# A change to a kernel

A Trainium2 kernel in Tile. Each change is traced through the code before it is run; then its result is given, and at the end why.

## The reference

~~~python
import jax, jax.numpy as jnp
from jax import lax
import numpy as np
D_MODEL = 1024
BATCH = 1
SEQ = 2048
DEPTH = 1
GRID_W = 64
HEAD_DIM = 64
A_HEADS = D_MODEL // (2 * HEAD_DIM)
A_KV_HEADS = A_HEADS // 4
A_WINDOW = 128
A_BLOCK = 128
B_HEADS = D_MODEL // (2 * HEAD_DIM)
B_KH_MAX = 8
B_KW = 16
D_FF = 4 * D_MODEL
EPS = 1e-6
A_WIDTH = A_HEADS * HEAD_DIM
A_KV_WIDTH = A_KV_HEADS * HEAD_DIM
B_WIDTH = B_HEADS * HEAD_DIM
IN_WIDTH = A_WIDTH + 2 * A_KV_WIDTH + 3 * B_WIDTH + 2 * D_MODEL
kernel_name = "hybrid_window_gqa_natten_gated_encoder"
def rms_norm(x, g):
    xf = x.astype(jnp.float32)
    var = jnp.mean(xf * xf, axis=-1, keepdims=True)
    return (xf * lax.rsqrt(var + EPS)).astype(x.dtype) * g
def alibi_slopes(n):
    return 2.0 ** (-8.0 * jnp.arange(1, n + 1, dtype=jnp.float32) / n)
def windowed_gqa(q, k, v, sink):
    b, s, _, d = q.shape
    nb = s // A_BLOCK
    grp = A_HEADS // A_KV_HEADS
    qb = q.reshape(b, nb, A_BLOCK, A_KV_HEADS, grp, d)
    pad = ((0, 0), (A_BLOCK, A_BLOCK), (0, 0), (0, 0))
    kp = jnp.pad(k, pad)
    vp = jnp.pad(v, pad)
    slopes = alibi_slopes(A_HEADS).reshape(A_KV_HEADS, grp)
    sink_f = sink.astype(jnp.float32).reshape(A_KV_HEADS, grp)
    scale = d ** -0.5
    def block(i):
        qi = qb[:, i]
        ki = lax.dynamic_slice_in_dim(kp, i * A_BLOCK, 3 * A_BLOCK, axis=1)
        vi = lax.dynamic_slice_in_dim(vp, i * A_BLOCK, 3 * A_BLOCK, axis=1)
        q_pos = i * A_BLOCK + jnp.arange(A_BLOCK)
        k_pos = (i - 1) * A_BLOCK + jnp.arange(3 * A_BLOCK)
        dist = jnp.abs(q_pos[:, None] - k_pos[None, :])
        valid = (dist <= A_WINDOW) & (k_pos[None, :] >= 0) & (k_pos[None, :] < s)
        sc = jnp.einsum('bqkgd,bskd->bkgqs', qi, ki).astype(jnp.float32) * scale
        sc = sc - slopes[:, :, None, None] * dist.astype(jnp.float32)
        sc = jnp.where(valid, sc, -jnp.inf)
        sink_col = jnp.broadcast_to(sink_f[None, :, :, None, None], sc.shape[:-1] + (1,))
        p = jax.nn.softmax(jnp.concatenate([sc, sink_col], axis=-1), axis=-1)[..., :-1]
        return jnp.einsum('bkgqs,bskd->bqkgd', p.astype(v.dtype), vi)
    out = lax.map(block, jnp.arange(nb))
    return jnp.moveaxis(out, 0, 1).reshape(b, s, A_WIDTH)
def neighborhood_attn(q, k, v, rpb):
    b, s, h, d = q.shape
    rows = s // GRID_W
    kh = min(B_KH_MAX, rows)
    qg = q.reshape(b, rows, GRID_W, h, d)
    kg = k.reshape(b, rows, GRID_W, h, d)
    vg = v.reshape(b, rows, GRID_W, h, d)
    cols = jnp.arange(GRID_W)
    col_start = jnp.clip(cols - B_KW // 2, 0, GRID_W - B_KW)
    col_idx = col_start[:, None] + jnp.arange(B_KW)[None, :]
    dc = col_idx - cols[:, None] + (B_KW - 1)
    rpb_f = rpb.astype(jnp.float32)
    scale = d ** -0.5
    def row(r):
        r0 = jnp.clip(r - kh // 2, 0, rows - kh)
        kr = lax.dynamic_slice_in_dim(kg, r0, kh, axis=1)
        vr = lax.dynamic_slice_in_dim(vg, r0, kh, axis=1)
        kn = kr[:, :, col_idx]
        vn = vr[:, :, col_idx]
        qr = lax.dynamic_index_in_dim(qg, r, axis=1, keepdims=False)
        sc = jnp.einsum('bchd,brckhd->bhcrk', qr, kn).astype(jnp.float32) * scale
        dr = r0 + jnp.arange(kh) - r + (B_KH_MAX - 1)
        bias = rpb_f[:, dr[:, None, None], dc[None, :, :]]
        sc = sc + jnp.transpose(bias, (0, 2, 1, 3))[None]
        p = jax.nn.softmax(sc.reshape(b, h, GRID_W, kh * B_KW), axis=-1)
        p = p.reshape(b, h, GRID_W, kh, B_KW).astype(v.dtype)
        return jnp.einsum('bhcrk,brckhd->bchd', p, vn)
    out = lax.map(row, jnp.arange(rows))
    return jnp.moveaxis(out, 0, 1).reshape(b, s, B_WIDTH)
def setup_inputs(seed: int = 0) -> dict:
    key = jax.random.key(seed)
    ks = jax.random.split(key, 14)
    f32 = jnp.float32
    def nrm(k, shape, scale):
        return jax.random.normal(k, shape, f32) * scale
    return {
        "x": nrm(ks[0], (BATCH, SEQ, D_MODEL), 1.0),
        "norm_mix": 1.0 + nrm(ks[1], (DEPTH, D_MODEL), 0.02),
        "w_in": nrm(ks[2], (DEPTH, D_MODEL, IN_WIDTH), D_MODEL ** -0.5),
        "b_gate": nrm(ks[3], (DEPTH, 2 * D_MODEL), 0.01),
        "sink": nrm(ks[4], (DEPTH, A_HEADS), 0.5),
        "rpb": nrm(ks[5], (DEPTH, B_HEADS, 2 * B_KH_MAX - 1, 2 * B_KW - 1), 0.1),
        "w_proj_a": nrm(ks[6], (DEPTH, A_WIDTH, D_MODEL), A_WIDTH ** -0.5),
        "w_proj_b": nrm(ks[7], (DEPTH, B_WIDTH, D_MODEL), B_WIDTH ** -0.5),
        "w_out": nrm(ks[8], (DEPTH, D_MODEL, D_MODEL), D_MODEL ** -0.5),
        "norm_mlp": 1.0 + nrm(ks[9], (DEPTH, D_MODEL), 0.02),
        "w_up": nrm(ks[10], (DEPTH, D_MODEL, D_FF), D_MODEL ** -0.5),
        "w_down": nrm(ks[11], (DEPTH, D_FF, D_MODEL), D_FF ** -0.5),
        "norm_final": 1.0 + nrm(ks[12], (D_MODEL,), 0.02),
    }
def reference(x, norm_mix, w_in, b_gate, sink, rpb, w_proj_a, w_proj_b, w_out,
              norm_mlp, w_up, w_down, norm_final):
    b, s, _ = x.shape
    sizes = [A_WIDTH, A_KV_WIDTH, A_KV_WIDTH, B_WIDTH, B_WIDTH, B_WIDTH, D_MODEL, D_MODEL]
    offsets = [int(o) for o in np.cumsum(sizes)[:-1]]
    for l in range(DEPTH):
        h = rms_norm(x, norm_mix[l])
        z = h @ w_in[l]
        q_a, k_a, v_a, q_b, k_b, v_b, g_a, g_b = jnp.split(z, offsets, axis=-1)
        y_a = windowed_gqa(q_a.reshape(b, s, A_HEADS, HEAD_DIM),
                           k_a.reshape(b, s, A_KV_HEADS, HEAD_DIM),
                           v_a.reshape(b, s, A_KV_HEADS, HEAD_DIM), sink[l])
        y_b = neighborhood_attn(q_b.reshape(b, s, B_HEADS, HEAD_DIM),
                                k_b.reshape(b, s, B_HEADS, HEAD_DIM),
                                v_b.reshape(b, s, B_HEADS, HEAD_DIM), rpb[l])
        gates = jax.nn.sigmoid((jnp.concatenate([g_a, g_b], axis=-1) + b_gate[l])
                               .astype(jnp.float32)).astype(x.dtype)
        merged = (gates[..., :D_MODEL] * (y_a @ w_proj_a[l])
                  + gates[..., D_MODEL:] * (y_b @ w_proj_b[l]))
        x = x + merged @ w_out[l]
        h2 = rms_norm(x, norm_mlp[l])
        x = x + jnp.square(jax.nn.relu(h2 @ w_up[l])) @ w_down[l]
    return rms_norm(x, norm_final)
_drawn_inputs = setup_inputs
def setup_inputs(seed=0):
    import zlib
    import numpy as np
    out = dict(_drawn_inputs(seed))
    spreads = {}
    factors = {'norm_mix': 8.0,
     'b_gate': 39.19,
     'sink': 8.0,
     'rpb': 6.998,
     'norm_mlp': 9.203,
     'norm_final': 8.252}
    for name, (base, spread) in spreads.items():
        noise = np.random.default_rng([zlib.crc32(name.encode()), seed]).standard_normal(out[name].shape)
        drawn = base * np.exp(spread * noise) if base else spread * noise
        out[name] = __import__('jax').numpy.asarray(drawn.astype(out[name].dtype))
    for name, factor in factors.items():
        out[name] = (out[name] * factor).astype(out[name].dtype)
    return out
~~~

## The kernel

This version passes the check below. Parts that the changes do not touch are left out, as marked.

~~~python
# ... lines 1 to 4 stand in the diff
from concourse.masks import make_identity
from concourse._compat import with_exitstack
F32 = mybir.dt.float32
F32R = mybir.dt.float32r
AF = mybir.ActivationFunctionType
ALU = mybir.AluOpType
PSUM = bass.MemoryType.PSUM
DRAM = bass.MemoryType.DRAM
D = 1024
S = 2048
HD = 64
AH = 8
BH = 8
FF = 4096
EPS = 1e-6
P = 128
KC = D // P
NB = 4
BT = 512
ROWS = 32
GW = 64
NEG = -1.0e30
O_QA, O_KA, O_VA, O_QB, O_KB, O_VB, O_GA, O_GB = 0, 512, 640, 768, 1280, 1792, 2304, 3328
B_R0 = [0, 4, 12, 20]
B_NR = [12, 16, 16, 12]
B_C0 = [0, 8, 24, 40]
B_W = [24, 32, 32, 24]
B_USE = [(0, 1), (0, 2), (0, 2), (1, 2), (1, 2), (2, 2), (2, 2), (3, 1)]
T_ROWS = 26
T_RO = 12
T_COFF = [8, 8, 8, 15]
T_W = [24, 32, 32, 24]
JT = [0, 1, 1, 2]
IT = [0, 1, 1, 2]
def bias_layout():
    off, at = {}, 0
    start = []
    for j in (0, 1, 3):
        start.append(at)
        for i in (0, 1, 3):
            off[(JT[j], IT[i])] = at - start[-1]
            at += B_NR[i] * B_W[j]
        start.append(at)
    return off, start, at
def host_constants():
    import numpy as np
# ... lines 51 to 54 left out
    off, start, total = bias_layout()
    mb = np.zeros((128, total), np.float32)
    at = 0
    for j in (0, 1, 3):
        for i in (0, 1, 3):
# ... lines 60 to 62 left out
            kc = B_C0[j] + np.arange(B_W[j])
            rs = np.clip(r - 4, 0, ROWS - 8)
            cs = np.clip(c - 8, 0, GW - 16)
            okr = (kr[None] >= rs[:, None]) & (kr[None] < rs[:, None] + 8)
            okc = (kc[None] >= cs[:, None]) & (kc[None] < cs[:, None] + 16)
            ok = okr[:, None, :, None] & okc[None, :, None, :]
            n = B_NR[i] * B_W[j]
            mb[:, at : at + n] = np.where(ok.reshape(128, n), np.float32(0), np.float32(NEG))
            at += n
    return da, mb
@with_exitstack
def encoder_layer(ctx, tc, x, norm_mix, w_in, b_gate, sink, rpb, w_pa, w_pb, w_out,
                  norm_mlp, w_up, w_down, norm_final, dist_a, mask_b, out):
    nc = tc.nc
    V, A, G, PE, SY = nc.vector, nc.scalar, nc.gpsimd, nc.tensor, nc.sync
    def pool(name, side=None, space=None, stack=None):
        kw = {"reuse_waits": "tile"} if space is not DRAM else {}
        if side:
            kw["side"] = side
        if space:
            kw["space"] = space
        return (stack or ctx).enter_context(tc.tile_pool(name=name, bufs=1, **kw))
    cp = pool("cp", side="left")
    wp = pool("wp", side="right")
    dp = pool("dp", space=DRAM)
    pp = pool("pp", space=PSUM)
    n_ps = [0]
    def psum(tag, bufs):
        n_ps[0] += 1
        return pp.tile([P, 512], F32, tag=tag, bufs=bufs, name=f"{tag}_{n_ps[0]}")
    n_t = [0]
    def T(pl, shape, dt, tag, bufs):
        n_t[0] += 1
        return pl.tile(shape, dt, tag=tag, bufs=bufs, name=f"{tag}_{n_t[0]}")
    ident = cp.tile([P, P], F32, name="ident")
    make_identity(nc, ident)
    g_mix = cp.tile([P, KC], F32, name="g_mix")
# ... lines 100 to 107 stand in the diff
    def bcast(ap1d, n):
        return bass.AP(ap1d.tensor, ap1d.offset, [[0, P], [1, n]])
    qs_a = [dp.tile([2, P, S], F32, name=f"qs_a{t}") for t in range(4)]
    qs_b = [dp.tile([2, P, S], F32, name=f"qs_b{t}") for t in range(4)]
# ... lines 112 to 118 stand in the diff
    x2d = [dp.tile([BT, D], F32, name=f"x2d{b}") for b in range(NB)]
    tabs = [dp.tile([BH, T_ROWS * w], F32, name=f"tab{n}") for n, w in enumerate((24, 32, 24))]
    pending = []
    def put(dst, src):
        pending.append((dst, src))
    def flush(keep=0):
        while len(pending) > keep:
            A.dma_start(*pending.pop(0))
# ... lines 127 to 139 stand in the diff
        return w[:, c : c + n]
    def mm3(ps, lh, ll, rh, rl, first, last):
        PE.matmul(ps, lh, rh, start=first, stop=False)
        PE.matmul(ps, lh, rl, start=False, stop=False)
        PE.matmul(ps, ll, rh, start=False, stop=last)
    def feature_tile(ps, hl, pages):
        hi, lo = pages
# ... lines 147 to 179 stand in the diff
                                   op0=ALU.mult, op1=ALU.subtract)
    def pages_of(pl, tag, bufs):
        return ([T(pl, [P, 4, BT], F32R, tag, bufs) for _ in range(2)],
                [T(pl, [P, 4, BT], F32R, tag, bufs) for _ in range(2)])
    s_h1 = ExitStack()
    s_h0 = ExitStack()
    s_x = ExitStack()
# ... lines 187 to 207 stand in the diff
            feature_tile(ps, hl, hp[b])
            th = T(wp, [P, BT], F32, "z", 2)
            tl = T(pl, [P, BT], F32, "el", 2)
            if tiled:
                pv = ps.rearrange("p (r j c) -> p j r c", r=8, j=4)
                hv, lv, hr, lr = (flipped(t) for t in (th, tl, th.bitcast(F32R), tl.bitcast(F32R)))
                A.copy(hr, pv)
                V.tensor_tensor(out=lr, in0=pv, in1=hv, op=ALU.subtract)
            else:
                A.activation(th.bitcast(F32R), ps, AF.Copy, scale=scale)
                V.scalar_tensor_tensor(out=tl.bitcast(F32R), in0=ps, scalar=scale, in1=th,
                                       op0=ALU.mult, op1=ALU.subtract)
            flush()
            for e in range(2):
                for z, t in enumerate((th, tl)):
                    put(dst[e, z * 64 : z * 64 + 64, b * BT : (b + 1) * BT], t[e * 64 : e * 64 + 64, :])
            yield
    def v_tile(pl, col, dst):
        hl = slice_of([(cols(w_in[0], col), KC)])
        yield
        for b in range(NB):
            ps = psum("mm", 3)
            feature_tile(ps, hl, hp[b])
            vt = T(wp, [P, BT], F32, "z", 2)
            A.copy(vt, ps)
            p2 = psum("mm", 3)
            for t in range(4):
                PE.transpose(p2[:, t * P : (t + 1) * P], vt[:, t * P : (t + 1) * P], ident)
            flush()
            v2 = T(pl, [P, 4, 2, 2, 64], F32, "v2", 1)
            p2v = p2.rearrange("p (t e d) -> p t e d", t=4, e=2)
            A.copy(v2[:, :, :, 0].bitcast(F32R), p2v)
            V.tensor_tensor(out=v2[:, :, :, 1].bitcast(F32R), in0=p2v, in1=v2[:, :, :, 0], op=ALU.subtract)
            put(dst[b * BT : (b + 1) * BT].rearrange("(t p) e d -> p t (e d)", p=P),
# ... lines 242 to 248 stand in the diff
        if b + 1 < NB:
            make_h(b + 1)
        for f in first:
            next(f, None)
    for f in first:
        next(f, None)
    flush()
    s_x.close()
    s_a = ExitStack()
    ap_ = pool("ap", side="left", stack=s_a)
    rp = rpb[0]
    for n, (w, lo_rel) in enumerate(((24, -8), (32, -8), (24, -15))):
        tb = T(ap_, [BH, T_ROWS, w], F32, "v2", 1)
        G.memset(tb, 0.0)
        ncol = min(w, 15 - lo_rel + 1)
        first = 15 + lo_rel
        SY.dma_start(tb[:, T_RO - 7 : T_RO + 8, 0:ncol], rp[:, :, first : first + ncol])
        SY.dma_start(tabs[n], tb.rearrange("h r w -> h (r w)"))
    dist = T(ap_, [P, 384], F32, "dist", 1)
    SY.dma_start(dist, dist_a)
    bias_a = [None] * 2
    def make_bias_a(g):
        t = T(ap_, [P, 4, 384], F32, "biasa", 1)
# ... lines 272 to 277 stand in the diff
        n = hi - lo
        base = (i - 1) * P
        q = T(ap_, [P, 4, P], F32R, "qa", 2)
        for t in range(2):
            SY.dma_start(q[:, 2 * t : 2 * t + 2, :].bitcast(F32),
                         qs_a[2 * g + t][:, :, i * P : (i + 1) * P].rearrange("e p t -> p e t"))
        ka = T(ap_, [P, 2, 384], F32R, "ka", 2)
        SY.dma_start(ka[:, 0, lo:hi].bitcast(F32), ks_a[g, :, base + lo : base + hi])
        SY.dma_start(ka[0:64, 1, lo:hi].bitcast(F32), ks_a[g, 64:128, base + lo : base + hi])
        SY.dma_start(ka[64:128, 1, lo:hi].bitcast(F32), ks_a[g, 0:64, base + lo : base + hi])
        v = T(ap_, [P, 3, P], F32R, "va", 3)
        SY.dma_start(v[:, c0:c1, :].bitcast(F32),
                     vs_a[base + lo : base + hi, g, :].rearrange("(c p) d -> p c d", p=P))
        s = T(ap_, [P, 4, 384], F32, "sa", 3)
        st = T(ap_, [P, 5, 4], F32, "sta", 4)
        mx, nm, sm, es, ri = (st[:, k, :] for k in range(5))
        for h in range(4):
            ps = psum("s", 2)
            PE.matmul(ps[:, :n], q[:, h, :], ka[:, 0, lo:hi], start=True, stop=False)
            PE.matmul(ps[:, :n], q[:, h, :], ka[:, 1, lo:hi], start=False, stop=True)
            V.tensor_tensor_reduce(out=s[:, h, lo:hi], in0=ps[:, :n], in1=bias_a[g][:, h, lo:hi], scale=1.0,
                                   scalar=sink_t[:, 4 * g + h : 4 * g + h + 1], op0=ALU.add, op1=ALU.max,
                                   accum_out=mx[:, h : h + 1])
        V.tensor_scalar(nm, mx, -1.0, None, ALU.mult)
        V.tensor_tensor(out=es, in0=sink_t[:, 4 * g : 4 * g + 4], in1=nm, op=ALU.add)
        A.activation(es, es, AF.Exp)
        for h in range(4):
            A.activation(s[:, h, lo:hi], s[:, h, lo:hi], AF.Exp, bias=nm[:, h : h + 1], accum_out=sm[:, h : h + 1])
        V.tensor_tensor(out=sm, in0=sm, in1=es, op=ALU.add)
        V.reciprocal(ri, sm)
        for h in range(4):
            G.tensor_scalar(s[:, h, lo:hi], s[:, h, lo:hi], ri[:, h : h + 1], 1.0, ALU.mult, ALU.mult)
        yield
        po = psum("av", 1)
        for c in range(c0, c1):
            pt = psum("pt", 2)
            for h in range(4):
                PE.transpose(pt[:, h * P : (h + 1) * P], s[:, h, c * P : (c + 1) * P], ident)
            ph = T(ap_, [P, 512], F32R, "ph", 3)
            pl = T(ap_, [P, 512], F32R, "pl", 3)
# ... lines 318 to 324 stand in the diff
        flush()
        put(y_a[g].rearrange("(h d) t -> d h t", d=64)[:, :, i * P : (i + 1) * P],
            t.rearrange("d (h q) -> d h q", h=4))
    def chain(gens):
        now = None
        for g in gens:
            next(g)
            if now is not None:
# ... lines 333 to 367 stand in the diff
        for b in blocks:
            ps = psum("mm", 3)
            feature_tile(ps, hl, hp[b])
            z = T(wp, [P, BT], F32, "z", 2)
# ... lines 372 to 381 stand in the diff
    boff, bstart, btotal = bias_layout()
    masks = T(bp, [P, btotal], F32, "masks", 1)
    SY.dma_start(masks, mask_b)
    jstart = {0: bstart[0], 1: bstart[2], 2: bstart[4]}
    jlen = {0: bstart[1] - bstart[0], 1: bstart[3] - bstart[2], 2: bstart[5] - bstart[4]}
    def make_bias_b(h, jt):
        j = (0, 1, 3)[jt]
        w = B_W[j]
        t = T(bp, [P, 1280], F32, "biasb", 2)
        for i in (0, 1, 3):
            n = B_NR[i] * w
            o = boff[(jt, IT[i])]
            first = h * T_ROWS * w + (B_R0[i] - 8 * i - 7 + T_RO) * w + (B_C0[j] - 16 * j - 15 + T_COFF[j])
            src = bass.AP(tabs[jt].tensor, tabs[jt].offset + first, [[w, 8], [1, 16], [1, n]])
            SY.dma_start(t[:, o : o + n], src)
        G.tensor_tensor(out=t[:, : jlen[jt]], in0=t[:, : jlen[jt]],
                        in1=masks[:, jstart[jt] : jstart[jt] + jlen[jt]], op=ALU.add)
        return t
    def load_k(h):
        k = T(bp, [P, S], F32R, "kb", 2)
        SY.dma_start(k.bitcast(F32), ks_b[h // 2][h % 2])
        return k
    def attn_b(h, j, k, bias):
        e, t = h % 2, h // 2
        w, jt = B_W[j], JT[j]
        kp = 4 * w
        q = T(bp, [P, 2, 4, P], F32R, "qb", 3)
        qv = qs_b[t][e].rearrange("p (i j t) -> p i j t", i=4, j=4)[:, :, j, :]
        SY.dma_start(q[:, 0].bitcast(F32), qv)
        SY.dma_start(q[0:64, 1].bitcast(F32), qv[64:128])
# ... lines 412 to 421 stand in the diff
        s = []
        for i in range(4):
            n = B_NR[i] * w
            ps = psum("s", 2)
            for z in range(2):
                PE.matmul(ps[:, :n], q[:, z, i, :], kv[:, B_R0[i] : B_R0[i] + B_NR[i], B_C0[j] : B_C0[j] + w],
                          start=z == 0, stop=z == 1)
            o = boff[(jt, IT[i])]
            si = T(bp, [P, 512], F32, "sb", 10)
            V.tensor_tensor_reduce(out=si[:, :n], in0=ps[:, :n], in1=bias[:, o : o + n], scale=1.0, scalar=-3.0e38,
                                   op0=ALU.add, op1=ALU.max, accum_out=mx[:, i : i + 1])
            s.append(si)
        V.tensor_scalar(nm, mx, -1.0, None, ALU.mult)
        for i in range(4):
            n = B_NR[i] * w
            A.activation(s[i][:, :n], s[i][:, :n], AF.Exp, bias=nm[:, i : i + 1], accum_out=sm[:, i : i + 1])
        V.reciprocal(ri, sm)
        for i in range(4):
            n = B_NR[i] * w
            G.tensor_scalar(s[i][:, :n], s[i][:, :n], ri[:, i : i + 1], 1.0, ALU.mult, ALU.mult)
        yield
        flush()
        po = psum("av", 1)
        first = True
        for pair in range(4):
            pt = psum("pt", 2)
            at, pieces = 0, []
            for c in (2 * pair, 2 * pair + 1):
                i0, ni = B_USE[c]
                for i in range(i0, i0 + ni):
                    rr = (4 * c - B_R0[i]) * w
                    PE.transpose(pt[:kp, at + (i - i0) * P : at + (i - i0 + 1) * P], s[i][:, rr : rr + kp], ident)
                pieces.append((c, i0, ni, at))
                at += ni * P
            ph = T(bp, [P, 512], F32R, "phb", 3)
            pl = T(bp, [P, 512], F32R, "plb", 3)
            A.copy(ph[:kp, :at], pt[:kp, :at])
            V.tensor_tensor(out=pl[:kp, :at], in0=pt[:kp, :at], in1=ph[:kp, :at].bitcast(F32), op=ALU.subtract)
            if pair == 0:
# ... lines 461 to 470 stand in the diff
        put(y_b[t].rearrange("(e d) (i j t) -> e d i j t", e=2, i=4, j=4)[e, :, :, j, :],
            y.rearrange("d (i t) -> d i t", i=4))
    def all_b():
        for h in range(BH):
            k = load_k(h)
            for j in range(4):
                if j != 2:
                    bias = make_bias_b(h, JT[j])
                u = attn_b(h, j, k, bias)
                next(u)
                yield u
    def ahead_of(units, n):
        ready = []
        for u in units:
            ready.append(u)
            if len(ready) > n:
# ... lines 487 to 502 stand in the diff
    pwo = pool("pwo", side="left", stack=s_wo)
    wo = []
    def load_wo(n):
        raw = T(wp, [P, KC, P], F32, "raw", 2)
        rv = raw.rearrange("p k f -> p (k f)")
        SY.dma_start(rv, w_out[0][n * P : (n + 1) * P, :])
        hl = T(pwo, [P, 2, D], F32R, "wo", 8)
        A.copy(hl[:, 0], rv)
        V.tensor_tensor(out=hl[:, 1], in0=rv, in1=hl[:, 0].bitcast(F32), op=ALU.subtract)
        wo.append(hl)
# ... lines 513 to 534 stand in the diff
            hl = slice_of([(cols(w_pa[0], f * P), 4), (cols(w_pb[0], f * P), 4)])
            parts = []
            for n in range(2):
                ps = psum("mm" if n == 0 else "s", 3 if n == 0 else 2)
                for c in range(4):
                    mm3(ps, hl[:, 0, 4 * n + c, :], hl[:, 1, 4 * n + c, :], yh[n][:, c], yl[n][:, c], c == 0, c == 3)
                g = T(wp if n else p4, [P, BT], F32, "z", 2)
                SY.dma_start(g, zg[b][0][n, f * P : (f + 1) * P, :])
                A.activation(g, g, AF.Sigmoid, bias=bg[:, 8 * n + f : 8 * n + f + 1])
                V.tensor_tensor(out=g, in0=ps, in1=g, op=ALU.mult)
                parts.append(g)
            G.tensor_tensor(out=parts[0], in0=parts[0], in1=parts[1], op=ALU.add)
            A.copy(mh[:, f], parts[0])
            V.tensor_tensor(out=ml[:, f], in0=parts[0], in1=mh[:, f].bitcast(F32), op=ALU.subtract)
# ... lines 549 to 591 stand in the diff
    old = None
    for m in range(2):
        acc = []
        for grp in range(NG):
            last = grp == NG - 1
            ats, wds = [], []
            if last and m == 0:
                nxt = x2_tiles(mp, "xin", 8, 2)
                normalised(mp, nxt)
            for f in range(grp * GF, (grp + 1) * GF):
# ... lines 602 to 610 stand in the diff
                    r = T(wp, [P, BT], F32, "z", 2)
                    A.activation(r, ps, AF.Relu)
                    V.tensor_tensor(out=r, in0=r, in1=r, op=ALU.mult)
                    A.copy(at[:, 0, b * BT : (b + 1) * BT], r)
                    G.tensor_tensor(out=at[:, 1, b * BT : (b + 1) * BT], in0=r,
                                    in1=at[:, 0, b * BT : (b + 1) * BT].bitcast(F32), op=ALU.subtract)
                ats.append(at)
                wds.append(wd)
# ... lines 619 to 625 stand in the diff
                    if b == 3:
# ... lines 627 to 633 stand in the diff
                    for n in range(GF):
# ... lines 635 to 641 stand in the diff
        "norm_mlp", "w_up", "w_down", "norm_final"]
_OUTS = [((1, 2048, 1024), "float32")]
def kernel(**inputs):
    import numpy as _np
    import concourse.bacc as _bacc
    import concourse.tile as _tile
    from concourse import mybir as _mybir
    from concourse.bass_utils import run_bass_kernel_spmd as _run
    nc = _bacc.Bacc("TRN2", target_bir_lowering=False, num_devices=1, dynamic_dma_scratch_size=1024)
    arrays, args = {}, []
    named = [(n, _np.ascontiguousarray(inputs[n])) for n in _INS]
    named += list(zip(("dist_a", "mask_b"), host_constants()))
    for name, a in named:
        arrays[f"in_{name}_dram"] = a
        args.append(nc.dram_tensor(f"in_{name}_dram", a.shape, _mybir.dt.from_np(a.dtype), kind="ExternalInput").ap())
    for i, (shape, dtype) in enumerate(_OUTS):
        dt = _mybir.dt.from_np(_np.dtype(dtype))
        args.append(nc.dram_tensor(f"out_{i}_dram", shape, dt, kind="ExternalOutput").ap())
    with _tile.TileContext(nc, schedule_with_timeline_sim=True) as tc:
        encoder_layer(tc, *args)
    r = _run(nc, [arrays], core_ids=[0])
    got = tuple(r.results[0][f"out_{i}_dram"] for i in range(len(_OUTS)))
    return got[0]
~~~

## The check

Each version is built for the chip and then run in the instruction-level simulator with its race detector on. The run must end, and the outputs must be finite and agree with the reference within bounds. A version can fail by a data race, a semaphore race, a deadlock, NaN or inf, wrong values, a read of memory that it has not written, or a refusal by the build. The simulator fills memory that was never written with NaN and refuses most reads of bytes that still belong to an earlier tile. Tile gives a tile its slot at its first write; tiles of one tag take their slots in the order in which the code first writes them, while other ready work may be reordered; a deadlock over slots is found when the kernel is built.

## Change 1, to the kernel above

~~~diff
--- before.py
+++ after.py
@@ -1,4 +1,4 @@
-from contextlib import ExitStack
+from contextlib import ExitStack, nullcontext
 import concourse.bass as bass
 import concourse.tile as tile
 from concourse import mybir
@@ -100,8 +100,11 @@
     g_mlp = cp.tile([P, KC], F32, name="g_mlp")
     bg = cp.tile([P, 16], F32, name="bg")
     sink_t = cp.tile([P, AH], F32, name="sink_t")
-    half = cp.tile([P, 1], F32, name="half")
-    G.memset(half, -0.5)
+    power = cp.tile([P, 1], F32, name="power")
+    G.memset(power, -0.5)
+    warm = cp.tile([P, 1], F32, name="warm")
+    G.memset(warm, 1.0)
+    A.activation(warm, warm, AF.Square)
     def flipped(t):
         (step, n), _ = t.ap
         return bass.AP(t.tensor, t.offset + P - 1, [[step, n], [P, 4], [-16, 8], [-1, 16]])
@@ -112,7 +115,7 @@
     ks_a = dp.tile([2, P, S], F32, name="ks_a")
     ks_b = [dp.tile([2, P, S], F32, name=f"ks_b{t}") for t in range(4)]
     vs_a = dp.tile([S, 2, P], F32, name="vs_a")
-    vs_b = [dp.tile([S, 2, P], F32, name=f"vs_b{t}") for t in range(4)]
+    vs_b = dp.tile([S, BH, P], F32, name="vs_b")
     zg = [[dp.tile([2, D, BT], F32, name=f"zg{b}")] for b in range(NB)]
     y_a = [dp.tile([256, S], F32, name=f"y_a{g}") for g in range(2)]
     y_b = [dp.tile([P, S], F32, name=f"y_b{t}") for t in range(4)]
@@ -127,13 +130,13 @@
     def split_weights(raw, hl):
         A.copy(hl[:, 0], raw)
         G.tensor_tensor(out=hl[:, 1], in0=raw, in1=hl[:, 0].bitcast(F32), op=ALU.subtract)
-    def slice_of(parts):
+    def slice_of(parts, pl=wp):
         raw = T(wp, [P, KC, P], F32, "raw", 2)
         at = 0
         for ap, n in parts:
             SY.dma_start(raw[:, at : at + n, :], ap.rearrange("(k p) f -> p k f", p=P))
             at += n
-        hl = T(wp, [P, 2, KC, P], F32R, "whl", 2)
+        hl = T(pl, [P, 2, KC, P], F32R, "whl", 2 if pl is wp else 1)
         split_weights(raw, hl)
         return hl
     def cols(w, c, n=P):
@@ -147,33 +150,29 @@
         for k in range(KC):
             mm3(ps, hl[:, 0, k, :], hl[:, 1, k, :], hi[k // 4][:, k % 4, :], lo[k // 4][:, k % 4, :],
                 k == 0, k == KC - 1)
+    last_dma = [None]
     def load_tile(pl, tag, bufs, rows):
-        halves = []
+        t = T(pl, [P, D], F32, tag, bufs)
+        last_dma[0] = SY.dma_start(t, rows).ins
+        return t
+    def rstd_of(pl, t):
+        st = T(pl, [P, 4], F32, "st", 4)
+        junk = T(pl, [P, 512], F32, "junk", 1)
         for n in range(2):
-            t = T(pl, [P, BT], F32, tag, bufs)
-            SY.dma_start(t, rows[:, n * BT : (n + 1) * BT])
-            halves.append(t)
-        return halves
-    def rstd_of(pl, halves):
-        st = T(pl, [P, 4], F32, "st", 4)
-        for n, t in enumerate(halves):
-            junk = T(pl, [P, BT], F32, "junk", 1)
-            A.activation(junk, t, AF.Square, accum_out=st[:, n : n + 1])
-        G.tensor_tensor(out=st[:, 2:3], in0=st[:, 0:1], in1=st[:, 1:2], op=ALU.add)
-        G.tensor_scalar(st[:, 2:3], st[:, 2:3], 1.0 / D, EPS, ALU.mult, ALU.add)
-        G.tensor_tensor(out=st[:, 3:4], in0=st[:, 2:3], in1=half, op=ALU.pow)
-        return st[:, 3:4]
+            A.activation(junk, t[:, n * 512 : (n + 1) * 512], AF.Square, accum_out=st[:, n : n + 1])
+        r = st[:, 2 : 3]
+        V.scalar_tensor_tensor(out=r, in0=st[:, 0:1], scalar=D * EPS, in1=st[:, 1:2], op0=ALU.add, op1=ALU.add)
+        G.tensor_tensor(out=r, in0=r, in1=power, op=ALU.pow)
+        return r
     def normalised(pl, tiles):
-        for halves in tiles:
-            r = rstd_of(pl, halves)
-            for t in halves:
-                V.tensor_scalar(t, t, r, None, ALU.mult)
-    def transposed(tiles, gain, pages, tag, bufs):
+        for t in tiles:
+            V.tensor_scalar(t, t, rstd_of(pl, t), float(D) ** 0.5, ALU.mult, ALU.mult)
+    def transposed(tiles, gain, pages, banks):
         hi, lo = pages
         for k in range(KC):
-            ps = psum(tag, bufs)
+            ps = psum(*banks[k % len(banks)])
             for t in range(4):
-                PE.transpose(ps[:, t * P : (t + 1) * P], tiles[t][k // 4][:, (k % 4) * P : (k % 4 + 1) * P], ident)
+                PE.transpose(ps[:, t * P : (t + 1) * P], tiles[t][:, k * P : (k + 1) * P], ident)
             h, l = hi[k // 4][:, k % 4, :], lo[k // 4][:, k % 4, :]
             A.activation(h, ps, AF.Copy, scale=gain[:, k : k + 1])
             V.scalar_tensor_tensor(out=l, in0=ps, scalar=gain[:, k : k + 1], in1=h.bitcast(F32),
@@ -187,21 +186,22 @@
     h1 = pool("h1", side="left", stack=s_h1)
     h0 = pool("h0", side="left", stack=s_h0)
     xp = pool("xp", side="left", stack=s_x)
-    with nc.allow_non_contiguous_dma(reason="small per-feature vectors"):
-        A.dma_start(g_mix, norm_mix[0].rearrange("(k p) -> p k", p=P))
-        A.dma_start(g_mlp, norm_mlp[0].rearrange("(k p) -> p k", p=P))
-        A.dma_start(bg, b_gate[0].rearrange("(k p) -> p k", p=P))
-    A.dma_start(sink_t, bcast(sink[0], AH))
     xf = x[0]
     hp = []
     def make_h(b):
         pg = pages_of(h1 if b else h0, "hT", 12 if b else 4)
-        tiles = [load_tile(xp, "xin", 16, xf[b * BT + t * P : b * BT + (t + 1) * P]) for t in range(4)]
+        tiles = [load_tile(xp, "xin", 8, xf[b * BT + t * P : b * BT + (t + 1) * P]) for t in range(4)]
+        if b == 0:
+            with tc.issue_after(last_dma[0]), nc.allow_non_contiguous_dma(reason="small per-feature vectors"):
+                SY.dma_start(g_mix, norm_mix[0].rearrange("(k p) -> p k", p=P))
+                SY.dma_start(g_mlp, norm_mlp[0].rearrange("(k p) -> p k", p=P))
+                SY.dma_start(bg, b_gate[0].rearrange("(k p) -> p k", p=P))
+                SY.dma_start(sink_t, bcast(sink[0], AH))
         normalised(xp, tiles)
-        transposed(tiles, g_mix, pg, "pt", 2)
+        transposed(tiles, g_mix, pg, (("pt", 2), ("s", 2), ("pt", 2), ("s", 2), ("av", 1)))
         hp.append(pg)
-    def qk_tile(pl, col, dst, scale, tiled=False):
-        hl = slice_of([(cols(w_in[0], col), KC)])
+    def qk_tile(pl, col, dst, scale, tiled=False, whl=wp):
+        hl = slice_of([(cols(w_in[0], col), KC)], whl)
         yield
         for b in range(NB):
             ps = psum("mm", 3)
@@ -242,7 +242,7 @@
                 v2.rearrange("p t e z d -> p t (e z d)"))
             yield
     make_h(0)
-    first = [qk_tile(xp, O_KA, ks_a, 1.0), v_tile(xp, O_VA, vs_a)]
+    first = [qk_tile(xp, O_KA, ks_a, 1.0), v_tile(xp, O_VA, vs_a), qk_tile(xp, O_QA, qs_a[0], 0.125, whl=xp)]
     for f in first:
         next(f)
     for b in range(NB):
@@ -272,6 +272,7 @@
         for h in range(4):
             G.tensor_scalar(t[:, h], dist, 2.0 ** -(4 * g + h + 1), 1.0, ALU.mult, ALU.mult)
         bias_a[g] = t
+    done = []
     def attn_a(g, i):
         c0, c1 = (1 if i == 0 else 0), (2 if i == 15 else 3)
         lo, hi = c0 * P, c1 * P
@@ -318,7 +319,8 @@
             A.copy(ph, pt)
             V.tensor_tensor(out=pl, in0=pt, in1=ph.bitcast(F32), op=ALU.subtract)
             PE.matmul(po, v[:, c, :], ph, start=c == c0, stop=False)
-            PE.matmul(po, v[:, c, :], pl, start=False, stop=c == c1 - 1)
+            last = PE.matmul(po, v[:, c, :], pl, start=False, stop=c == c1 - 1).ins
+        done.append(last)
         t = T(ap_, [64, 512], F32, "ya", 2)
         A.copy(t, po[64:128, :])
         V.tensor_tensor(out=t, in0=po[0:64, :], in1=t, op=ALU.add)
@@ -333,35 +335,41 @@
                 yield from now
             now = g
         yield from now
-    def drive(units, filler, share, ahead=1):
+    def drive(units, ahead=1):
         live = []
-        for n, u in enumerate(units):
+        for u in units:
             next(u)
             live.append(u)
             if len(live) > ahead:
                 next(live.pop(0), None)
-            for _ in range(share(n)):
-                next(filler, None)
         for u in live:
             next(u, None)
-    def all_a():
-        for g in range(2):
-            make_bias_a(g)
-            for i in range(16):
-                yield attn_a(g, i)
-    flush()
-    for _ in chain([qk_tile(ap_, O_QA, qs_a[0], 0.125), qk_tile(ap_, O_QA + P, qs_a[1], 0.125)]):
+    def paced(filler, pieces, total, rest, lag):
+        for n in pieces:
+            at = n * 32 // (total - rest) - lag if n < total - rest else 31
+            with tc.issue_after(done[at]) if at >= 0 else nullcontext():
+                next(filler, None)
+    def units_a(g):
+        make_bias_a(g)
+        for i in range(16):
+            yield attn_a(g, i)
+    for _ in chain([qk_tile(ap_, O_QA + P, qs_a[1], 0.125)]):
         pass
     flush()
     dense = [qk_tile(ap_, O_QA + 2 * P, qs_a[2], 0.125), qk_tile(ap_, O_QA + 3 * P, qs_a[3], 0.125)]
     for t in range(4):
         dense.append(qk_tile(ap_, O_QB + t * P, qs_b[t], 1.0, tiled=True))
         dense.append(qk_tile(ap_, O_KB + t * P, ks_b[t], 0.125))
-        dense.append(v_tile(ap_, O_VB + t * P, vs_b[t]))
     fill = chain(dense)
-    drive(all_a(), fill, lambda n: 2 if n % 4 != 3 else 1)
-    for _ in fill:
-        pass
+    drive(units_a(0))
+    paced(fill, range(8), 40, 0, 3)
+    flush()
+    drive(units_a(1))
+    last_a = done[-1]
+    paced(fill, range(8, 40), 40, 0, 3)
+    del done[:]
+    flush()
+    s_a.close()
     def gate_tile(f, blocks):
         hl = slice_of([(cols(w_in[0], O_GA + f * P), KC)])
         yield
@@ -372,10 +380,33 @@
             A.copy(z, ps)
             A.dma_start(zg[b][0][f // 8, (f % 8) * P : (f % 8 + 1) * P, :], z)
             yield
-    for _ in chain(gate_tile(f, (0,)) for f in range(16)):
+    gates_0 = chain(gate_tile(f, (0,)) for f in range(16))
+    s_v = ExitStack()
+    vp = pool("vp", side="left", stack=s_v)
+    with tc.issue_after(last_a):
+        for _ in range(4):
+            next(gates_0)
+    hl = T(vp, [P, 2, KC, BT], F32R, "whl", 1)
+    for half in range(2):
+        raw = T(vp, [P, 4, BT], F32, "raw", 2)
+        SY.dma_start(raw, w_in[0][half * BT : half * BT + BT, O_VB : O_VB + BT].rearrange("(k p) f -> p k f", p=P))
+        split_weights(raw, hl[:, :, 4 * half : 4 * half + 4])
+    for tok in range(0, S, P):
+        ps = psum("mm", 3)
+        hi, lo = hp[tok // BT]
+        at = slice(tok % BT, tok % BT + P)
+        for k in range(KC):
+            mm3(ps, hi[k // 4][:, k % 4, at], lo[k // 4][:, k % 4, at], hl[:, 0, k, :], hl[:, 1, k, :], k == 0, k == KC - 1)
+        v2 = T(vp, [P, BH, 2, 64], F32, "v2", 2)
+        pv = ps.rearrange("p (e d) -> p e d", e=BH)
+        A.copy(v2[:, :, 0].bitcast(F32R), pv)
+        V.tensor_tensor(out=v2[:, :, 1].bitcast(F32R), in0=pv, in1=v2[:, :, 0], op=ALU.subtract)
+        flush()
+        put(vs_b[tok : tok + P], v2.rearrange("p e z d -> p e (z d)"))
+    flush()
+    s_v.close()
+    for _ in gates_0:
         pass
-    flush()
-    s_a.close()
     s_h0.close()
     s_b = ExitStack()
     bp = pool("bp", side="left", stack=s_b)
@@ -412,10 +443,10 @@
         SY.dma_start(q[64:128, 1].bitcast(F32), qv[0:64])
         yield
         v = T(bp, [P, 8, P], F32R, "vb", 2)
-        vsrc = vs_b[t].rearrange("(c r w) e d -> c r w e d", r=4, w=GW)
+        vsrc = vs_b.rearrange("(c r w) e d -> c r w e d", r=4, w=GW)
         for r in range(4):
             SY.dma_start(v[r * w : (r + 1) * w].bitcast(F32),
-                         vsrc[:, r, B_C0[j] : B_C0[j] + w, e, :].rearrange("c w d -> w c d"))
+                         vsrc[:, r, B_C0[j] : B_C0[j] + w, h, :].rearrange("c w d -> w c d"))
         st = T(bp, [P, 4, 4], F32, "stb", 4)
         mx, nm, sm, ri = (st[:, n, :] for n in range(4))
         kv = k.rearrange("p (r c) -> p r c", c=GW)
@@ -461,10 +492,11 @@
                 pieces.reverse()
             for c, i0, ni, o in pieces:
                 for z, src in enumerate((ph, pl)):
-                    PE.matmul(po[:, i0 * P : (i0 + ni) * P], v[:kp, c, :],
+                    last = PE.matmul(po[:, i0 * P : (i0 + ni) * P], v[:kp, c, :],
                               src[:kp, o : o + ni * P], start=first, stop=(c == 7 and z == 1),
-                              skip_group_check=True)
+                              skip_group_check=True).ins
                     first = False
+        done.append(last)
         y = T(bp, [64, BT], F32, "yb", 2)
         A.copy(y, po[64:128, :])
         V.tensor_tensor(out=y, in0=po[0:64, :], in1=y, op=ALU.add)
@@ -487,16 +519,32 @@
                 yield ready.pop(0)
         yield from ready
     fill = chain(gate_tile(f, (1, 2, 3)) for f in range(16))
-    for _ in range(2):
-        next(fill)
-    drive(ahead_of(all_b(), 1), fill, lambda n: 2 if n % 3 == 0 else 1)
+    drive(ahead_of(all_b(), 1))
     flush()
     s_b.close()
     pg_r = pool("pg_r", side="right")
     s_4 = ExitStack()
     p4 = pool("p4", side="right", stack=s_4)
-    for _ in fill:
-        pass
+    def load_y(b):
+        yh, yl = [], []
+        for n in range(2):
+            h = T(pg_r, [P, 4, BT], F32R, "page", 4)
+            l = T(pg_r, [P, 4, BT], F32R, "page", 4)
+            for c in range(4):
+                raw = T(p4, [P, BT], F32, "yraw", 2)
+                src = (y_a[c // 2][(c % 2) * P : (c % 2 + 1) * P] if n == 0 else y_b[c])[:, b * BT : (b + 1) * BT]
+                SY.dma_start(raw, src)
+                hc, lc = h[:, c], l[:, c]
+                if n == 1:
+                    raw = flipped(raw)
+                    hc, lc = (t.rearrange("p (r j c) -> p j r c", r=8, j=4) for t in (hc, lc))
+                A.copy(hc, raw)
+                V.tensor_tensor(out=lc, in0=raw, in1=hc.bitcast(F32), op=ALU.subtract)
+            yh.append(h)
+            yl.append(l)
+        return yh, yl
+    first_y = load_y(0)
+    paced(fill, range(48), 48, 6, 4)
     s_h1.close()
     h2e = pool("h2e", side="left")
     s_wo = ExitStack()
@@ -513,22 +561,7 @@
     def x2_tiles(pl, tag, bufs, b):
         return [load_tile(pl, tag, bufs, x2d[b][t * P : (t + 1) * P]) for t in range(4)]
     for b in range(NB):
-        yh, yl = [], []
-        for n in range(2):
-            h = T(pg_r, [P, 4, BT], F32R, "page", 4)
-            l = T(pg_r, [P, 4, BT], F32R, "page", 4)
-            for c in range(4):
-                raw = T(p4, [P, BT], F32, "yraw", 2)
-                src = (y_a[c // 2][(c % 2) * P : (c % 2 + 1) * P] if n == 0 else y_b[c])[:, b * BT : (b + 1) * BT]
-                SY.dma_start(raw, src)
-                hc, lc = h[:, c], l[:, c]
-                if n == 1:
-                    raw = flipped(raw)
-                    hc, lc = (t.rearrange("p (r j c) -> p j r c", r=8, j=4) for t in (hc, lc))
-                A.copy(hc, raw)
-                V.tensor_tensor(out=lc, in0=raw, in1=hc.bitcast(F32), op=ALU.subtract)
-            yh.append(h)
-            yl.append(l)
+        yh, yl = first_y if b == 0 else load_y(b)
         mh = T(p4, [P, KC, BT], F32R, "mh", 1)
         ml = T(p4, [P, KC, BT], F32R, "ml", 1)
         for f in range(8):
@@ -549,43 +582,45 @@
             if b == 0:
                 load_wo(f)
         if b == NB - 1:
-            tiles = x2_tiles(p4, "xr", 10, 1)
+            tiles = x2_tiles(p4, "xr", 5, 1)
             normalised(p4, tiles)
             h2_second = pages_of(pg_r, "page", 4)
-            transposed(tiles, g_mlp, h2_second, "av", 1)
+            transposed(tiles, g_mlp, h2_second, (("av", 1),))
         tiles = []
         for t in range(4):
             row0 = b * BT + t * P
-            halves = load_tile(p4, "xr", 10, xf[row0 : row0 + P])
+            xt = load_tile(p4, "xr", 5, xf[row0 : row0 + P])
             for c in range(2):
-                xt = halves[c]
+                xc = xt[:, c * BT : (c + 1) * BT]
                 ps = psum("pt", 2)
                 for k in range(KC):
                     mm3(ps, mh[:, k, t * P : (t + 1) * P], ml[:, k, t * P : (t + 1) * P],
                         wo[k][:, 0, c * BT : (c + 1) * BT], wo[k][:, 1, c * BT : (c + 1) * BT], k == 0, k == KC - 1)
-                V.tensor_tensor(out=xt, in0=ps, in1=xt, op=ALU.add)
-                flush()
-                put(x2d[b][t * P : (t + 1) * P, c * BT : (c + 1) * BT], xt)
-            tiles.append(halves)
+                V.tensor_tensor(out=xc, in0=ps, in1=xc, op=ALU.add)
+            flush()
+            put(x2d[b][t * P : (t + 1) * P], xt)
+            tiles.append(xt)
         if b == 0:
             h2_first = pages_of(h2e, "h2e", 4)
             flush()
             normalised(p4, tiles)
-            transposed(tiles, g_mlp, h2_first, "av", 1)
+            transposed(tiles, g_mlp, h2_first, (("av", 1),))
     flush()
     s_4.close()
     s_wo.close()
     mp = pool("mp", side="left")
     gf = mp.tile([P, D], F32, name="gf")
     SY.dma_start(gf, bcast(norm_final, D))
+    G.tensor_scalar(gf, gf, float(D) ** 0.5, 1.0, ALU.mult, ALU.mult)
     def finish(m, acc):
         for t in range(8):
             r = rstd_of(mp, acc[t])
+            row0 = (8 * m + t) * P
             for c in range(2):
-                V.scalar_tensor_tensor(out=acc[t][c], in0=acc[t][c], scalar=r,
+                half = acc[t][:, c * BT : (c + 1) * BT]
+                V.scalar_tensor_tensor(out=half, in0=half, scalar=r,
                                        in1=gf[:, c * BT : (c + 1) * BT], op0=ALU.mult, op1=ALU.mult)
-                row0 = (8 * m + t) * P
-                SY.dma_start(out[0, row0 : row0 + P, c * BT : (c + 1) * BT], acc[t][c])
+                SY.dma_start(out[0, row0 : row0 + P, c * BT : (c + 1) * BT], half)
     GF = 2
     NG = FF // P // GF
     pages = [h2_first, h2_second]
@@ -602,9 +637,9 @@
                 hl = slice_of([(cols(w_up[0], f * P), KC)])
                 raw = T(mp, [P, D], F32, "rawd", 2)
                 SY.dma_start(raw, w_down[0][f * P : (f + 1) * P, :])
-                wd = T(mp, [P, 2, D], F32R, "wd", 4)
+                wd = T(mp, [P, 2, D], F32R, "wd", 3)
                 split_weights(raw, wd)
-                at = T(mp, [P, 2, 2 * BT], F32R, "at", 4)
+                at = T(mp, [P, 2, 2 * BT], F32R, "at", 3)
                 for b in range(2):
                     ps = psum("mm", 3)
                     feature_tile(ps, hl, pages[b])
@@ -619,7 +654,7 @@
             if grp == 0:
                 if old is not None:
                     finish(0, old)
-                acc = x2_tiles(mp, "acc", 17, 2 * m) + x2_tiles(mp, "acc", 17, 2 * m + 1)
+                acc = x2_tiles(mp, "acc", 8, 2 * m) + x2_tiles(mp, "acc", 8, 2 * m + 1)
             if last and m == 0:
                 pages = []
                 for b in (2, 3):
@@ -627,7 +662,7 @@
                         nxt = x2_tiles(mp, "xin", 8, 3)
                         normalised(mp, nxt)
                     pages.append(pages_of(h2e, "h2e", 4) if b == 2 else pages_of(pg_r, "page", 4))
-                    transposed(nxt, g_mlp, pages[-1], "av", 1)
+                    transposed(nxt, g_mlp, pages[-1], (("mm", 3),))
             for t in range(8):
                 for c in range(2):
                     ps = psum("s" if c else "pt", 2)
@@ -635,7 +670,8 @@
                         mm3(ps, ats[n][:, 0, t * P : (t + 1) * P], ats[n][:, 1, t * P : (t + 1) * P],
                             wds[n][:, 0, c * BT : (c + 1) * BT], wds[n][:, 1, c * BT : (c + 1) * BT],
                             n == 0, n == GF - 1)
-                    V.tensor_tensor(out=acc[t][c], in0=ps, in1=acc[t][c], op=ALU.add)
+                    half = acc[t][:, c * BT : (c + 1) * BT]
+                    V.tensor_tensor(out=half, in0=ps, in1=half, op=ALU.add)
         old = acc
     finish(1, acc)
 _INS = ["x", "norm_mix", "w_in", "b_gate", "sink", "rpb", "w_proj_a", "w_proj_b", "w_out",
~~~

### Trace

1. Hunks in order.
- a. `half` becomes `power`; new `warm` tile, memset then squared.
- b. `vs_b` becomes one DRAM tile [S, 8, 128].
- c. `slice_of` takes a pool; "whl" has 1 buffer outside `wp`.
- d. `load_tile` loads [128, 1024]; `rstd_of` and `normalised` are rescaled; `transposed` cycles PSUM tags.
- e. Small vector DMAs move to SY inside `make_h(0)`; "xin" 16 to 8.
- f. `qs_a[0]` joins `first` with its weights in `xp`.
- g. `done` records the last AV matmul; `drive` loses its filler; `paced` adds `issue_after` edges; `s_a` closes earlier.
- h. New token-major V_B projection in pool `vp`.
- i. `attn_b` reads `vs_b[..., h, :]`; `load_y(0)` is traced before `paced(fill, range(48), 48, 6, 4)`.
- j. "xr" 10 to 5, "acc" 17 to 8, "wd" and "at" 4 to 3; `gf` scaled by 32; MLP transposes on "mm".

2. Norm arithmetic. r = (s0 + D·EPS + s1)^-0.5. The true factor is (sum/D + EPS)^-0.5 = sqrt(D)·r. `normalised` multiplies by `float(D) ** 0.5`; `finish` takes it from the scaled `gf`. `st[:, 0:2]` is written by the two accumulating Squares before V reads it; all operands are SBUF, so GpSimd `pow` touches no PSUM. `power` and `warm` are memset before use. The values agree.

3. Small vectors. `g_mix` is loaded before `transposed` in `make_h(0)`; `sink_t`, `bg`, `g_mlp` are read later. The edge points back to the fourth x load, which waits only on a free "xin" slot, so no cycle forms.

4. PSUM. Tags mm 3, s 2, pt 2, av 1 make 8 banks, with the same bufs at every call. In `transposed`, k = 0..7 gives pt, s, pt, s, av, pt, s, pt; each tile is drained by A and V within its own k.

5. `first` with three generators. `wp` "whl" holds K_A and V_A (2 of 2); Q0 sits in `xp` with 1. Shared "raw" (2): the third raw waits for the first split only. "el" (2) in `xp`: K0 puts four DMAs; `v_tile` flushes them; Q0 allocates the second `tl`, flushes, puts. K1 allocates `tl` on K0's slot, whose DMAs are traced. "z" (2): th(K0), vt(V0), then th(Q0) reuses th(K0), flushed in V0. th(K1) reuses vt(V0), read only by transposes. vt(V1) reuses th(Q0), flushed in K1. "v2" (1) is allocated after the `flush()` in `v_tile`. Every reuse follows traced readers.

6. `chain` count. Lines 333 to 334 show `yield from now`; the weight `next(g)` does not surface, so 10 generators give 40 pieces and 16 gate tiles of 3 blocks give 48, matching the constants. The first yield statement is consumed by `next(g)`, so each outer `next` traces one block's puts. Pieces 0..7 are `qs_a[2]` and `qs_a[3]`; `flush()` follows, then `drive(units_a(1))` reads them. After piece 39 `flush()` empties `pending` before `s_a.close()`. The attention put of the last unit is flushed by the next piece.

7. `paced` indices, first call: at = n·32//40 − 3 gives −3, −3, −2, −1, 0, 1, 1, 2 with 16 entries in `done`. Second: n = 8 gives 3, n = 20 gives 13, n = 39 gives 28, with 32 entries. Third: n = 0 gives −4, n = 41 gives 27, n ≥ 42 gives 31, with 32 B units after `del done[:]`. All in range.

8. Can these edges close a cycle? Each edge runs to an earlier traced matmul. Units of g = 1 need pieces 0..7, which follow `done[0..2]` of g = 0, independent of them. Filler tags (mm, z, el, raw, whl) are not used by attention in the printed lines, which uses s, pt, av. Group 1's "biasa" waits on group 0 only. "v2" in `ap_` now holds only `tb`. No cycle appears.

9. V_B block. `raw` holds 512 rows as k = 4·half..+3, columns 1792..2304. `split_weights(raw, hl[:, :, 4*half:4*half+4])` indexes `[:, 0]` to [128, 4, 512], matching raw. The matmul has stationary h [128 features, 128 tokens] and moving 512 columns: one bank, tokens on partitions, start at k = 0. `mm3` forms hi·hi, hi·lo, lo·hi. Columns split as 8 heads of 64, stored hi then lo per head, the layout `attn_b` expects, with h = 2t + e replacing (t, e). "v2" (2): tile n reuses n−2, flushed in trip n−1. All 2048 rows are written. `vp` needs 32 + 16 + 8 = 56 KiB, in the space `ap_` released (sa 18, ph/pl 12, ka 6, biasa 6, others, about 58 KiB). `hp[0]` lives until `s_h0.close()`, after it.

10. `gates_0`: four `next` calls trace four blocks and hold at most two `wp` "whl" tiles; the `vp` block uses its own tags apart from "mm". The remainder drains before `h0` closes.

11. `load_y(0)` moved ahead. `y_a` and `y_b` are flushed before it. It fills "page" 4 of 4 with `p4` "yraw"; none of it needs `zg`. Is the space there while `h1` is open? `pg_r` and `p4` were already opened before the old `for _ in fill`, and p4's tags keep their size (xr 5×4 KiB equals 10×2 KiB). Sum: h1 96, wp 28, pg_r 32, p4 about 64 exceeds 208 KiB, as it did before. How the builder places pools is not shown, a residual risk. `zg[1..3]` is complete after piece 47, before its reads.

12. "xr" (5). b = 0 holds four tiles through `transposed`. At b = 3 four normalised tiles are released by their transposes, then four more load. `flush()` precedes each put, so at most one tile is pending; b = 0 flushes before `normalised` overwrites. Five slots suffice.

13. "acc" (8) against the former spare. At m = 1, grp 0, `finish(0, old)` is traced before the eight new loads; each new load waits for its old tile's output DMA, issued earlier on SY and dependent only on m = 0 work plus A, V, G ops needing no acc slot. Meanwhile "wd"/"at" (3) stall group 1's second tile until group 0's down matmuls finish, and these need only the acc loads. Two tiles are live per group, so 3 is enough.

14. MLP "xin" (8 of 4 KiB) doubles to 32 KiB; wd saves 8, at 8, acc 2: net −2 KiB. Transposes on "mm" follow the group's up matmuls and drain at once.

15. Weighing. No certain fault was found in values, reads or slot reuse. The possible ones are a slot cycle from `issue_after` edges and SBUF placement around `vp` or the early pages, both at build. The riskiest new access is the `attn_a(1, i)` read of `qs_a[2..3]`, closed by the `flush()` after `paced(fill, range(8), 40, 0, 3)`. The forecast is a pass.

Verdict before the run: it passes the check (chance of passing: 70 in 100).

### Result

The version passed the check.

## Why change 1 passed

A near version produced NaN or inf:

~~~text
NonfiniteError: qs_a2_82 has 32768 nan elements, 100%
~~~

From that version to this one:

~~~diff
--- before.py
+++ after.py
@@ -345,18 +345,13 @@
         for u in live:
             next(u, None)
-    def paced(filler, total, rest, lag):
-        for n in range(total):
+    def paced(filler, pieces, total, rest, lag):
+        for n in pieces:
             at = n * 32 // (total - rest) - lag if n < total - rest else 31
             with tc.issue_after(done[at]) if at >= 0 else nullcontext():
                 next(filler, None)
-        for _ in filler:
-            pass
-        del done[:]
-    def all_a():
-        for g in range(2):
-            make_bias_a(g)
-            for i in range(16):
-                yield attn_a(g, i)
-    flush()
+    def units_a(g):
+        make_bias_a(g)
+        for i in range(16):
+            yield attn_a(g, i)
     for _ in chain([qk_tile(ap_, O_QA + P, qs_a[1], 0.125)]):
         pass
@@ -367,7 +362,11 @@
         dense.append(qk_tile(ap_, O_KB + t * P, ks_b[t], 0.125))
     fill = chain(dense)
-    drive(all_a())
+    drive(units_a(0))
+    paced(fill, range(8), 40, 0, 3)
+    flush()
+    drive(units_a(1))
     last_a = done[-1]
-    paced(fill, 36, 0, 3)
+    paced(fill, range(8, 40), 40, 0, 3)
+    del done[:]
     flush()
     s_a.close()
@@ -546,5 +545,5 @@
         return yh, yl
     first_y = load_y(0)
-    paced(fill, 48, 6, 4)
+    paced(fill, range(48), 48, 6, 4)
     s_h1.close()
     h2e = pool("h2e", side="left")
~~~

The weak point is the read of `qs_a[2 * g + t]` in `attn_a` for g = 1, that is `qs_a[2]` and `qs_a[3]`. Their writers, the first two generators of `dense`, `put` only when `fill` is advanced, and the change takes the filler out of `drive`. Tile orders a read behind the writes traced before it; this rule comes from the order of the code and is borne out by the message.

In the near version `drive(all_a())` traced all 32 units before `paced(fill, 36, 0, 3)` first advanced `fill`, so the loads of group 1 had no earlier writer. The message names `qs_a2_82` with 32768 NaN elements, 100%: the size of one `q` load, 2 × 128 × 128, likely the load for t = 0 of an early unit of group 1.

Here `paced(fill, range(8), 40, 0, 3)` traces 2 generators × 4 blocks, the `flush()` after it issues the puts of the eighth block, and only then `drive(units_a(1))` runs. The kernel before the change was protected by the filler in `drive`: 28 pieces were traced during the 16 units of group 0. On a chip (not run) the near version would likely load stale HBM bytes as queries.

The trace in hindsight. The forecast was right. Step 6 decided it; step 15 named the same `flush()`.

False steps:
- Step 11, "exceeds 208 KiB": that figure assumes a 16 KiB descriptor scratch out of 224 KiB, while the kernel sets `dynamic_dma_scratch_size=1024`, so the limit is likely higher and the sum of about 220 KiB need not exceed it.
- Step 9, "about 58 KiB": the tags of `ap_` sum to 18 + 12 + 6 + 6 + qa 4 + va 4.5 + el 4 + ya 4 + v2 3.25 + dist 1.5 + sta 0.4, about 64 KiB.
- Step 6, "Lines 333 to 334 show `yield from now`": only one of the two does.

Step 11 left pool placement to the builder. The pass settles the doubts on slot cycles and space.

To carry over. When a change moves the point at which a producing generator is advanced, list each DRAM tile it fills and confirm that its puts and the `flush()` that issues them are traced before the first consumer's load.
